# Placement of the first RMS-norm inside the first projection, and the order of the final norm's PSUM accumulations

A Trainium2 kernel in Tile, reviewed for correctness before it was run.

## The reference

~~~python
import jax, jax.numpy as jnp
from jax import lax
import numpy as np
D_MODEL = 2048
BATCH = 1
SEQ = 256
DEPTH = 1
DEC_BATCH = 8
DEC_SEQ = 1
PAST_LEN = 256
PAGE_SIZE = 128
N_HEADS = 8
HEAD_DIM = 128
KV_HEADS = 2
HPG = N_HEADS // KV_HEADS
ATTN_DIM = N_HEADS * HEAD_DIM
KV_DIM = KV_HEADS * HEAD_DIM
POOL_DIM = D_MODEL - ATTN_DIM
POOL_WINDOWS = (2, 4, 8, 16)
POOL_GROUPS = len(POOL_WINDOWS)
POOL_GW = POOL_DIM // POOL_GROUPS
POOL_BUF = max(POOL_WINDOWS) - 1
N_BRANCH = 3
PROJ_DIM = ATTN_DIM + 2 * N_BRANCH * KV_DIM + N_BRANCH * N_HEADS + POOL_DIM
ROT_DIM = HEAD_DIM // 4
ROPE_THETA = 500000.0
CMP_LEN = 32
CMP_STRIDE = 16
CMP_HID = HEAD_DIM
SEL_BLOCK = 64
SEL_TOPK = 16
WINDOW = 512
WIN_QBLK = 128
SEL_QBLK = 64
D_FF = 4 * D_MODEL
EPS = 1e-6
SCALE = HEAD_DIM ** -0.5
FORCE_SCORE = 1e4
NEG_INF = -1e30
kernel_name = 'nsa_pool_hybrid_step'
def rms_norm(x, g):
    x32 = x.astype(jnp.float32)
    y = x32 * lax.rsqrt(jnp.mean(x32 * x32, axis=-1, keepdims=True) + EPS)
    return (y * g.astype(jnp.float32)).astype(x.dtype)
def masked_softmax(s, mask):
    s = jnp.where(mask, s.astype(jnp.float32), NEG_INF)
    m = jnp.max(s, axis=-1, keepdims=True)
    e = jnp.where(mask, jnp.exp(s - m), 0.0)
    d = jnp.sum(e, axis=-1, keepdims=True)
    return e / jnp.where(d > 0, d, 1.0)
def partial_rope(x, pos):
    half = ROT_DIM // 2
    inv = jnp.power(ROPE_THETA, -jnp.arange(half, dtype=jnp.float32) * (2.0 / ROT_DIM))
    ang = pos.astype(jnp.float32)[:, None] * inv[None, :]
    cos = jnp.cos(ang)[None, :, None, :]
    sin = jnp.sin(ang)[None, :, None, :]
    x32 = x.astype(jnp.float32)
    x1, x2 = x32[..., :half], x32[..., half:ROT_DIM]
    out = jnp.concatenate([x1 * cos - x2 * sin, x1 * sin + x2 * cos, x32[..., ROT_DIM:]], axis=-1)
    return out.astype(x.dtype)
def project(h, w_in, pos):
    B, T, _ = h.shape
    z = h @ w_in
    sizes = [ATTN_DIM] + [KV_DIM] * (2 * N_BRANCH) + [N_BRANCH * N_HEADS, POOL_DIM]
    offs = np.cumsum(sizes)[:-1].tolist()
    q, kc, vc, ks, vs, kw, vw, gl, u = jnp.split(z, offs, axis=-1)
    kvh = lambda a: a.reshape(B, T, KV_HEADS, HEAD_DIM)
    q = partial_rope(q.reshape(B, T, N_HEADS, HEAD_DIM), pos)
    kc, ks, kw = partial_rope(kvh(kc), pos), partial_rope(kvh(ks), pos), partial_rope(kvh(kw), pos)
    vc, vs, vw = kvh(vc), kvh(vs), kvh(vw)
    gates = jax.nn.sigmoid(gl.astype(jnp.float32)).reshape(B, T, N_HEADS, N_BRANCH)
    return q, kc, vc, ks, vs, kw, vw, gates, u
def compress(rows, pos_emb, w1, w2):
    B, L, G, D = rows.shape
    r = CMP_LEN // CMP_STRIDE
    n_chunk = L // CMP_STRIDE
    ch = rows[:, :n_chunk * CMP_STRIDE].reshape(B, n_chunk, CMP_STRIDE, G, D)
    n_cmp = n_chunk - r + 1
    blocks = jnp.concatenate([ch[:, i:i + n_cmp] for i in range(r)], axis=2)
    blocks = blocks + pos_emb[None, None, :, None, :]
    flat = blocks.transpose(0, 1, 3, 2, 4).reshape(B, n_cmp, G, CMP_LEN * D)
    return jax.nn.gelu(flat @ w1) @ w2
def cmp_branch(q, k_rows, v_rows, q_pos, cmp_w):
    kc = compress(k_rows, *cmp_w[0])
    vc = compress(v_rows, *cmp_w[1])
    B, T = q.shape[:2]
    n_cmp = kc.shape[1]
    blk_end = jnp.arange(n_cmp) * CMP_STRIDE + CMP_LEN - 1
    mask = blk_end[None, :] <= q_pos[:, None]
    qg = q.reshape(B, T, KV_HEADS, HPG, HEAD_DIM)
    s = jnp.einsum('btghd,bngd->bghtn', qg, kc).astype(jnp.float32) * SCALE
    p = masked_softmax(s, mask)
    o = jnp.einsum('bghtn,bngd->btghd', p, vc.astype(jnp.float32))
    return o.reshape(B, T, N_HEADS, HEAD_DIM).astype(q.dtype), p
def select_blocks(p_cmp, q_pos, n_sel):
    n_cmp = p_cmp.shape[-1]
    cs = jnp.arange(n_cmp) * CMP_STRIDE
    ss = jnp.arange(n_sel) * SEL_BLOCK
    cmp_to_sel = ((cs[:, None] < ss[None, :] + SEL_BLOCK) & (cs[:, None] + CMP_LEN > ss[None, :])).astype(jnp.float32)
    imp = jnp.einsum('bghtn,ns->bgts', p_cmp, cmp_to_sel)
    j = jnp.arange(n_sel)[None, :]
    jt = (q_pos // SEL_BLOCK)[:, None]
    force = (j == 0) | (j == jt) | (j == jt - 1)
    valid = j <= jt
    score = jnp.where(force, FORCE_SCORE, jnp.where(valid, imp, -1.0))
    _, idx = lax.top_k(score, min(SEL_TOPK, n_sel))
    return idx
def to_blocks(rows, n_sel):
    B, L, G, D = rows.shape
    rows = jnp.pad(rows, ((0, 0), (0, n_sel * SEL_BLOCK - L), (0, 0), (0, 0)))
    return rows.reshape(B, n_sel, SEL_BLOCK, G, D).transpose(0, 3, 1, 2, 4)
def sel_attend(q, kb, vb, idx, q_pos):
    B, Tq = q.shape[:2]
    take = jax.vmap(jax.vmap(lambda blocks, ix: blocks[ix]))
    kg = take(kb, idx).reshape(B, KV_HEADS, Tq, -1, HEAD_DIM)
    vg = take(vb, idx).reshape(B, KV_HEADS, Tq, -1, HEAD_DIM)
    kpos = (idx[..., None] * SEL_BLOCK + jnp.arange(SEL_BLOCK)).reshape(B, KV_HEADS, Tq, -1)
    mask = (kpos <= q_pos[None, None, :, None])[:, :, None]
    qg = q.reshape(B, Tq, KV_HEADS, HPG, HEAD_DIM)
    s = jnp.einsum('btghd,bgtkd->bghtk', qg, kg).astype(jnp.float32) * SCALE
    p = masked_softmax(s, mask)
    o = jnp.einsum('bghtk,bgtkd->btghd', p, vg.astype(jnp.float32))
    return o.reshape(B, Tq, N_HEADS, HEAD_DIM).astype(q.dtype)
def sel_attend_blocked(q, kb, vb, idx, q_pos):
    B, T = q.shape[:2]
    nc = T // SEL_QBLK
    qs = q.reshape(B, nc, SEL_QBLK, N_HEADS, HEAD_DIM).swapaxes(0, 1)
    ids = idx.reshape(B, KV_HEADS, nc, SEL_QBLK, -1).transpose(2, 0, 1, 3, 4)
    ps = q_pos.reshape(nc, SEL_QBLK)
    out = lax.map(lambda a: sel_attend(a[0], kb, vb, a[1], a[2]), (qs, ids, ps))
    return out.swapaxes(0, 1).reshape(B, T, N_HEADS, HEAD_DIM)
def win_attend_band(q, k, v):
    B, T = q.shape[:2]
    nb = T // WIN_QBLK
    nprev = WINDOW // WIN_QBLK
    pad = ((0, 0), (WINDOW, 0), (0, 0), (0, 0))
    kp = jnp.pad(k, pad).reshape(B, nb + nprev, WIN_QBLK, KV_HEADS, HEAD_DIM)
    vp = jnp.pad(v, pad).reshape(B, nb + nprev, WIN_QBLK, KV_HEADS, HEAD_DIM)
    kband = jnp.concatenate([kp[:, i:i + nb] for i in range(nprev + 1)], axis=2)
    vband = jnp.concatenate([vp[:, i:i + nb] for i in range(nprev + 1)], axis=2)
    q_pos = jnp.arange(T).reshape(nb, WIN_QBLK)
    k_pos = (jnp.arange(nb) * WIN_QBLK)[:, None] - WINDOW + jnp.arange((nprev + 1) * WIN_QBLK)[None, :]
    kq = k_pos[:, None, :]
    qq = q_pos[:, :, None]
    mask = (kq <= qq) & (kq > qq - WINDOW) & (kq >= 0)
    qb = q.reshape(B, nb, WIN_QBLK, KV_HEADS, HPG, HEAD_DIM)
    s = jnp.einsum('bnqghd,bnkgd->bghnqk', qb, kband).astype(jnp.float32) * SCALE
    p = masked_softmax(s, mask)
    o = jnp.einsum('bghnqk,bnkgd->bnqghd', p, vband.astype(jnp.float32))
    return o.reshape(B, T, N_HEADS, HEAD_DIM).astype(q.dtype)
def win_attend_dense(q, k, v, q_pos, k_pos):
    B, T = q.shape[:2]
    kq = k_pos[None, :]
    qq = q_pos[:, None]
    mask = (kq <= qq) & (kq > qq - WINDOW) & (kq >= 0)
    qg = q.reshape(B, T, KV_HEADS, HPG, HEAD_DIM)
    s = jnp.einsum('btghd,bkgd->bghtk', qg, k).astype(jnp.float32) * SCALE
    p = masked_softmax(s, mask)
    o = jnp.einsum('bghtk,bkgd->btghd', p, v.astype(jnp.float32))
    return o.reshape(B, T, N_HEADS, HEAD_DIM).astype(q.dtype)
def pool_mix(u_ext, t_pos, pool_w, pool_scale):
    B, Lx, C = u_ext.shape
    T = Lx - POOL_BUF
    c = jnp.cumsum(u_ext.astype(jnp.float32), axis=1)
    c = jnp.concatenate([jnp.zeros((B, 1, C), jnp.float32), c], axis=1)
    end = c[:, POOL_BUF + 1:]
    u_new = u_ext[:, POOL_BUF:].astype(jnp.float32)
    diffs = []
    for g, w in enumerate(POOL_WINDOWS):
        lo, hi = g * POOL_GW, (g + 1) * POOL_GW
        start = c[:, POOL_BUF + 1 - w:POOL_BUF + 1 - w + T, lo:hi]
        cnt = jnp.minimum(w, t_pos + 1).astype(jnp.float32)[None, :, None]
        diffs.append((end[..., lo:hi] - start) / cnt - u_new[..., lo:hi])
    d = jnp.stack(diffs, axis=2)
    y = jnp.einsum('btgc,gce->btge', d, pool_w.astype(jnp.float32)).reshape(B, T, C)
    return (y * pool_scale.astype(jnp.float32)).astype(u_ext.dtype)
def merge(o_cmp, o_sel, o_win, gates, y_pool, w_o):
    B, T = o_cmp.shape[:2]
    o = gates[..., 0:1] * o_cmp + gates[..., 1:2] * o_sel + gates[..., 2:3] * o_win
    o = o.astype(y_pool.dtype).reshape(B, T, ATTN_DIM)
    return jnp.concatenate([o, y_pool], axis=-1) @ w_o
def mixer_prompt(h, w_in, cmp_w, pool_w, pool_scale, w_o):
    B, T, _ = h.shape
    pos = jnp.arange(T, dtype=jnp.int32)
    q, kc, vc, ks, vs, kw, vw, gates, u = project(h, w_in, pos)
    o_cmp, p_cmp = cmp_branch(q, kc, vc, pos, cmp_w)
    n_sel = -(-T // SEL_BLOCK)
    idx = select_blocks(p_cmp, pos, n_sel)
    o_sel = sel_attend_blocked(q, to_blocks(ks, n_sel), to_blocks(vs, n_sel), idx, pos)
    o_win = win_attend_band(q, kw, vw)
    u_ext = jnp.concatenate([jnp.zeros((B, POOL_BUF, POOL_DIM), u.dtype), u], axis=1)
    y_pool = pool_mix(u_ext, pos, pool_w, pool_scale)
    out = merge(o_cmp, o_sel, o_win, gates, y_pool, w_o)
    wb = min(WINDOW, T)
    kv_rows = jnp.stack([kc, vc, ks, vs], axis=2)
    win_state = jnp.stack([kw[:, T - wb:], vw[:, T - wb:]], axis=2)
    return out, kv_rows, win_state, u_ext[:, -POOL_BUF:]
def mixer_sample(h, cache_kv, win_kv, pool_state, page_table, w_in, cmp_w, pool_w, pool_scale, w_o):
    B, T, _ = h.shape
    n_pages = page_table.shape[1]
    past_len = n_pages * cache_kv.shape[1]
    pos = past_len + jnp.arange(T, dtype=jnp.int32)
    q, kc, vc, ks, vs, kw, vw, gates, u = project(h, w_in, pos)
    past = cache_kv[page_table].reshape(B, past_len, 4, KV_HEADS, HEAD_DIM)
    kc_all = jnp.concatenate([past[:, :, 0], kc], axis=1)
    vc_all = jnp.concatenate([past[:, :, 1], vc], axis=1)
    ks_all = jnp.concatenate([past[:, :, 2], ks], axis=1)
    vs_all = jnp.concatenate([past[:, :, 3], vs], axis=1)
    L = past_len + T
    o_cmp, p_cmp = cmp_branch(q, kc_all, vc_all, pos, cmp_w)
    n_sel = -(-L // SEL_BLOCK)
    idx = select_blocks(p_cmp, pos, n_sel)
    o_sel = sel_attend(q, to_blocks(ks_all, n_sel), to_blocks(vs_all, n_sel), idx, pos)
    wb = win_kv.shape[1]
    kw_all = jnp.concatenate([win_kv[:, :, 0], kw], axis=1)
    vw_all = jnp.concatenate([win_kv[:, :, 1], vw], axis=1)
    k_pos = past_len - wb + jnp.arange(wb + T, dtype=jnp.int32)
    o_win = win_attend_dense(q, kw_all, vw_all, pos, k_pos)
    u_ext = jnp.concatenate([pool_state, u], axis=1)
    y_pool = pool_mix(u_ext, pos, pool_w, pool_scale)
    out = merge(o_cmp, o_sel, o_win, gates, y_pool, w_o)
    kv_rows = jnp.stack([kc, vc, ks, vs], axis=2)
    win_state = jnp.stack([kw_all[:, -wb:], vw_all[:, -wb:]], axis=2)
    return out, kv_rows, win_state, u_ext[:, -POOL_BUF:]
def sq_relu_mlp(h, w_up, w_down):
    a = jax.nn.relu(h @ w_up)
    return (a * a) @ w_down
def setup_inputs(seed: int = 0) -> dict:
    key = jax.random.key(seed)
    ks = jax.random.split(key, 24)
    f32 = jnp.float32
    nrm = lambda k, shape, scale: jax.random.normal(k, shape, f32) * scale
    gain = lambda k: 1.0 + 0.05 * jax.random.normal(k, (DEPTH, D_MODEL), f32)
    n_pages = PAST_LEN // PAGE_SIZE
    n_used = DEC_BATCH * n_pages
    n_phys = n_used + max(1, n_used // 4)
    wb = min(WINDOW, PAST_LEN)
    page_table = jax.random.permutation(ks[5], n_phys)[:n_used].reshape(DEC_BATCH, n_pages).astype(jnp.int32)
    return {
        'x_prompt': nrm(ks[0], (BATCH, SEQ, D_MODEL), 1.0),
        'x_sample': nrm(ks[1], (DEC_BATCH, DEC_SEQ, D_MODEL), 1.0),
        'cache_kv': nrm(ks[2], (DEPTH, n_phys, PAGE_SIZE, 4, KV_HEADS, HEAD_DIM), 1.0),
        'state_win_kv': nrm(ks[3], (DEPTH, DEC_BATCH, wb, 2, KV_HEADS, HEAD_DIM), 1.0),
        'state_pool': nrm(ks[4], (DEPTH, DEC_BATCH, POOL_BUF, POOL_DIM), 1.0),
        'page_table': page_table,
        'norm_mix_pre': gain(ks[6]),
        'w_in': nrm(ks[7], (DEPTH, D_MODEL, PROJ_DIM), D_MODEL ** -0.5),
        'cmp_pos_k': nrm(ks[8], (DEPTH, CMP_LEN, HEAD_DIM), 0.1),
        'cmp_w1_k': nrm(ks[9], (DEPTH, CMP_LEN * HEAD_DIM, CMP_HID), (CMP_LEN * HEAD_DIM) ** -0.5),
        'cmp_w2_k': nrm(ks[10], (DEPTH, CMP_HID, HEAD_DIM), CMP_HID ** -0.5),
        'cmp_pos_v': nrm(ks[11], (DEPTH, CMP_LEN, HEAD_DIM), 0.1),
        'cmp_w1_v': nrm(ks[12], (DEPTH, CMP_LEN * HEAD_DIM, CMP_HID), (CMP_LEN * HEAD_DIM) ** -0.5),
        'cmp_w2_v': nrm(ks[13], (DEPTH, CMP_HID, HEAD_DIM), CMP_HID ** -0.5),
        'pool_w': nrm(ks[14], (DEPTH, POOL_GROUPS, POOL_GW, POOL_GW), POOL_GW ** -0.5),
        'pool_scale': 0.5 + 0.1 * jax.random.normal(ks[15], (DEPTH, POOL_DIM), f32),
        'w_o': nrm(ks[16], (DEPTH, D_MODEL, D_MODEL), D_MODEL ** -0.5),
        'norm_mix_post': gain(ks[17]),
        'norm_mlp_pre': gain(ks[18]),
        'w_up': nrm(ks[19], (DEPTH, D_MODEL, D_FF), D_MODEL ** -0.5),
        'w_down': nrm(ks[20], (DEPTH, D_FF, D_MODEL), D_FF ** -0.5),
        'norm_mlp_post': gain(ks[21]),
    }
def reference(x_prompt, x_sample, cache_kv, state_win_kv, state_pool, page_table,
              norm_mix_pre, w_in, cmp_pos_k, cmp_w1_k, cmp_w2_k, cmp_pos_v, cmp_w1_v, cmp_w2_v,
              pool_w, pool_scale, w_o, norm_mix_post, norm_mlp_pre, w_up, w_down, norm_mlp_post):
    y_p, y_s = x_prompt, x_sample
    kv_p, kv_s, win_p, win_s, pool_p, pool_s = [], [], [], [], [], []
    for l in range(DEPTH):
        cmp_w = ((cmp_pos_k[l], cmp_w1_k[l], cmp_w2_k[l]), (cmp_pos_v[l], cmp_w1_v[l], cmp_w2_v[l]))
        mw = (w_in[l], cmp_w, pool_w[l], pool_scale[l], w_o[l])
        m, kv_r, w_st, p_st = mixer_prompt(rms_norm(y_p, norm_mix_pre[l]), *mw)
        y_p = y_p + rms_norm(m, norm_mix_post[l])
        y_p = y_p + rms_norm(sq_relu_mlp(rms_norm(y_p, norm_mlp_pre[l]), w_up[l], w_down[l]), norm_mlp_post[l])
        kv_p.append(kv_r)
        win_p.append(w_st)
        pool_p.append(p_st)
        m, kv_r, w_st, p_st = mixer_sample(rms_norm(y_s, norm_mix_pre[l]), cache_kv[l], state_win_kv[l],
                                           state_pool[l], page_table, *mw)
        y_s = y_s + rms_norm(m, norm_mix_post[l])
        y_s = y_s + rms_norm(sq_relu_mlp(rms_norm(y_s, norm_mlp_pre[l]), w_up[l], w_down[l]), norm_mlp_post[l])
        kv_s.append(kv_r)
        win_s.append(w_st)
        pool_s.append(p_st)
    kv_prompt = jnp.stack(kv_p)
    kv_sample = jnp.stack(kv_s)
    win_prompt = jnp.stack(win_p)
    win_sample = jnp.stack(win_s)
    pool_prompt = jnp.stack(pool_p)
    pool_sample = jnp.stack(pool_s)
    return (y_p, y_s, kv_prompt, kv_sample, win_prompt, win_sample, pool_prompt, pool_sample)
_drawn_inputs = setup_inputs
def setup_inputs(seed=0):
    import zlib
    import numpy as np
    out = dict(_drawn_inputs(seed))
    spreads = {}
    factors = {'cmp_pos_k': 8.0}
    for name, (base, spread) in spreads.items():
        noise = np.random.default_rng([zlib.crc32(name.encode()), seed]).standard_normal(out[name].shape)
        drawn = base * np.exp(spread * noise) if base else spread * noise
        out[name] = __import__('jax').numpy.asarray(drawn.astype(out[name].dtype))
    for name, factor in factors.items():
        out[name] = (out[name] * factor).astype(out[name].dtype)
    return out
~~~

## The kernel before

This version read memory that it had not written, or went out of bounds:

~~~text
RuntimeError: Attempt to read data for sbuf tensor rB_126 (id: 22) accessed memory that's uninitialized
~~~

Parts that the change does not touch are left out, as marked.

~~~python
from contextlib import ExitStack
import numpy as np
import concourse.bass as bass
import concourse.tile as tile
from concourse import mybir
from concourse._compat import with_exitstack
F32 = mybir.dt.float32
F32R = mybir.dt.float32r
I32 = mybir.dt.int32
AF = mybir.ActivationFunctionType
ALU = mybir.AluOpType
AX = mybir.AxisListType
D = 2048
SEQ = 256
NB = 8
T = SEQ + NB
HD = 128
NH = 8
KT = D // 128
DFF = 8192
PROJ = 3608
PAST = 256
NCMP = 15
POOLW = (2, 4, 8, 16)
EPS = 1e-6
SCALE = HD ** -0.5
NEG = -1e30
RC = 292
NCOL = 290
FFC = 16
_LAYOUT = [("ident", 128), ("mk0", 144), ("mk1", 272), ("cos", T), ("sin", T), ("smask", 8),
           ("c64", 256), ("sel1", 64), ("sel2", 64), ("ohb", 128), ("gsel", 24), ("gselc", 24),
           ("inv", 64), ("pw", 32), ("sumsel", 32), ("tok16", 8)]
_OFF = {}
# ... lines 35 to 38 left out
NCST = _n
def _constants():
# ... lines 41 to 49 left out
    inv = np.power(np.float32(500000.0), -np.arange(half, dtype=np.float32) * np.float32(2.0 / 32))
    pos = np.concatenate([np.arange(SEQ), np.full(NB, PAST)]).astype(np.float32)
    ang = (pos[None, :] * inv.astype(np.float32)[:, None]).astype(np.float32).astype(np.float64)
    cos, sin = np.cos(ang), np.sin(ang)
# ... lines 54 to 79 left out
    put("inv", np.tile(np.stack([1.0 / np.minimum(w, t16 + 1) for w in POOLW])[None], (128, 1, 1)))
    pw = np.zeros((120, 4, 8), np.float32)
    for i, w in enumerate(POOLW):
        for b in range(8):
            for j in range(15):
# ... lines 85 to 91 left out
def nsa_pool_step(ctx: ExitStack, tc: tile.TileContext, ins, outs):
# ... lines 93 to 97 left out
    def pool(stack, name, bufs, side="left", **kw):
        return stack.enter_context(tc.tile_pool(name=name, bufs=bufs, side=side, reuse_waits="tile", **kw))
    PS = bass.MemoryType.PSUM
# ... lines 101 to 106 left out
    def pmain():
        return ps_main.tile([128, 512], F32, name="pm", tag="pm")
    def pmisc():
        return ps_misc.tile([128, 512], F32, name="px", tag="px")
    def pacc(tag):
        return ps_acc.tile([128, 512], F32, name="pa", tag=tag)
    cs = const.tile([128, NCST], F32, name="cs")
# ... lines 114 to 121 left out
    h_hi = hp.tile([128, KT, T], F32R, name="h_hi")
    h_lo = hp.tile([128, KT, T], F32R, name="h_lo")
    xT = big.tile([128, KT, T], F32, name="xT", tag="X")
# ... lines 125 to 130 left out
    def dma_to(n):
        while done["dma"] < min(n, len(plan)):
            i = done["dma"]
            src, a, b = plan[i]
            raw = wp.tile([128, 2048], F32, name="raw", tag="raw")
            dst = raw[:, :a * b].rearrange("p (a b) -> p a b", a=a)
            if i == 0:
                for h in range(2):
                    s_ = slice(h * (a // 2), (h + 1) * (a // 2))
                    nc.sync.dma_start(dst[:, s_], src[:, s_])
            else:
                nc.sync.dma_start(dst, src)
            raws[i] = raw
            done["dma"] += 1
    def conv_to(h):
        while done["conv"] <= min(h, 2 * len(plan) - 1):
# ... lines 147 to 151 left out
            wh = wp.tile([128, 1024], F32R, name="wh", tag="wh")[:, :hw]
            wl = wp.tile([128, 1024], F32R, name="wl", tag="wl")[:, :hw]
# ... lines 154 to 157 left out
            if j == 1:
                dma_to(i + 4)
    def mm3(out, wh, wl, xh, xl, first, last):
        nc.tensor.matmul(out, wh, xh, start=first, stop=False)
        nc.tensor.matmul(out, wh, xl, start=False, stop=False)
        nc.tensor.matmul(out, wl, xh, start=False, stop=last)
    def lin_plan(w, row0, col0, order):
        return [(chunk(w[0, row0 + k * 128:row0 + k * 128 + 512, col0:col0 + 512].rearrange("(k p) f -> p k f", p=128),
                       4, 512), k) for k in order[::4]]
    def linear(chunks, xh, xl, evac, before=None):
        ps = [pmain() for _ in range(4)]
        n = len(chunks)
        for ci, (c, k0) in enumerate(chunks):
            for h in range(2):
                if before:
# ... lines 173 to 187 left out
    def run(main, fill=None, ratio=1.0):
        acc_ = 0.0
        for _ in main:
            acc_ += ratio
            while fill is not None and acc_ >= 1.0:
                acc_ -= 1.0
                if next(fill, "end") == "end":
# ... lines 195 to 201 left out
    def merge(a, b, na, nb):
        ea = eb = 0.0
        live = {"a": a, "b": b}
        while live:
            k = "a" if ("b" not in live or ("a" in live and ea / na <= eb / nb)) else "b"
            if next(live[k], "end") == "end":
                del live[k]
                continue
            if k == "a":
                ea += 1
            else:
                eb += 1
            yield
# ... lines 215 to 227 left out
    NFC = DFF // 128 // FFC
# ... lines 229 to 232 left out
    xr = [big.tile([128, 2, 2, 512], F32, name=f"xr{i}", tag=f"C{i}") for i in range(2)]
    xs_rows = tp.tile([128, 128], F32, name="xs_rows", tag="xs_rows", bufs=1)
    g_rows = tp.tile([72, 128], F32, name="g_rows", tag="g_rows", bufs=1)
# ... lines 236 to 244 left out
    nc.scalar.dma_start(xs_rows, x_s.rearrange("b o (c p) -> (b o c) p", p=128))
    for i, gv in enumerate((g_mix_pre, g_mix_post, g_mlp_pre, g_mlp_post)):
        nc.scalar.dma_start(g_rows[16 * i:16 * i + 16, :], gv.rearrange("o (k p) -> (o k) p", p=128))
    nc.scalar.dma_start(g_rows[64:72, :], pool_sc.rearrange("o (k p) -> (o k) p", p=128))
    pt_i = const.tile([1, 16], I32, name="pt_i")
    nc.scalar.dma_start(pt_i, ptab.rearrange("b n -> (b n)")[None, :])
    nc.gpsimd.dma_start(cs[:, 128:], cst[:, 128:])
    ones = const.tile([128, 128], F32, name="ones")
    nc.vector.memset(ones, 1.0)
    ss = const.tile([128, 6], F32, name="ss")
    nc.vector.memset(ss, 0.0)
    gains = const.tile([128, 72], F32, name="gains")
# ... lines 257 to 261 left out
    nc.tensor.transpose(pxs[:, :128], xs_rows, ident)
    nc.vector.tensor_copy(xT[:, :, SEQ:T], pxs[:, :128].rearrange("p (t c) -> p c t", t=NB))
    def x_tiles(j):
        px = pmisc()
        for k in range(2):
            for i in range(2):
                kt = 2 * j + k
                c, f = divmod(kt, 4)
                nc.tensor.transpose(px[:, k * 256 + i * 128:k * 256 + (i + 1) * 128],
                                    xr[c // 2][:, c % 2, i, f * 128:(f + 1) * 128], ident)
        nc.vector.tensor_copy(xT[:, 2 * j:2 * j + 2, 0:SEQ], px.rearrange("p (k t) -> p k t", k=2))
        for k in range(2):
            kt = 2 * j + k
# ... lines 275 to 277 left out
    rB = const.tile([128, T], F32, name="rB", tag="rB")
    rtok = const.tile([128, 3], F32, name="rtok")
    nrtok = const.tile([128, 3], F32, name="nrtok")
# ... lines 281 to 289 left out
    def first_norm():
# ... lines 291 to 296 left out
        s2 = tp.tile([128, 3], F32, name="s2t", tag="s2t", bufs=1)
        nc.vector.tensor_tensor(s2[:, 0:2], ss[:, 0:4:2], ss[:, 1:4:2], op=ALU.add)
        dg = tp.tile([128, T], F32, name="dg", tag="hx", bufs=1)
        for i in range(2):
            nc.vector.tensor_scalar(dg[:, i * 128:(i + 1) * 128], ident, s2[:, i:i + 1], None, op0=ALU.mult)
        nc.vector.tensor_scalar(dg[:, SEQ:T], C("tok16"), ss[:, 4:5], None, op0=ALU.mult)
        pr2 = pmisc()
        nc.vector.memset(s2[:, 2:3], 1.0)
        nc.tensor.matmul(pr2[:8, 0:1], C("tok16"), ss[:, 4:5], start=True, stop=True)
        nc.vector.tensor_copy(s2[:8, 2:3], pr2[:8, 0:1])
        yield
        pr = pmisc()
        nc.tensor.matmul(pr[:, :T], ones, dg, start=True, stop=True)
        v = tp.tile([128, 2, T], F32, name="rv", tag="sm", bufs=2)
        rstd_of(rB, pr[:, :T], v)
        v = tp.tile([128, 2, T], F32, name="rv", tag="sm", bufs=2)
        rstd_of(rtok, s2, v)
        nc.vector.tensor_scalar(nrtok, rtok, -1.0, None, op0=ALU.mult)
        yield
    zq = zp.tile([128, 8, T], F32, name="zq")
    zc = zp.tile([128, 4, T], F32, name="zc")
    kx = zp.tile([128, 2, 16 + T], F32, name="kx")
    zvs = zp.tile([128, 2, T], F32, name="zvs")
    zw = zp.tile([128, 4, T], F32, name="zw")
# ... lines 321 to 326 left out
    def rope(v):
        sw = tp.tile([128, 2, T], F32, name="sw", tag="sm", bufs=2)[:32]
# ... lines 329 to 338 left out
    gw = tp.tile([128, KT, 32], F32, name="gw", tag="gw", bufs=1)
    G = const.tile([128, 3, 24], F32, name="G")
    def gates():
# ... lines 342 to 349 left out
        gT = tp.tile([128, T], F32, name="gT", tag="sm", bufs=2)
        nc.vector.tensor_copy(gT, pgt[:, :T])
        yield
        for i, (a, n) in enumerate(((0, 128), (128, 128), (256, 8))):
            pz = pmisc()
            nc.tensor.matmul(pz[:n, :24], gT[:, a:a + n], C("sumsel")[:, :24], start=True, stop=True)
            nc.scalar.activation(G[:n, i, :], pz[:n, :24], AF.Exp, scale=nrtok[:n, i:i + 1])
            nc.vector.tensor_scalar(G[:n, i, :], G[:n, i, :], 1.0, None, op0=ALU.add)
            nc.vector.reciprocal(G[:n, i, :], G[:n, i, :])
            yield
    kcS = zp.tile([128, 256], F32, name="kcS")
    vcR = zp.tile([128, 2, 128], F32, name="vcR")
    vcP = zp.tile([16, 2, 128], F32, name="vcP")
# ... lines 363 to 365 left out
    def cmp_tiles():
        Rh = big.tile([128, 16, RC], F32R, name="Rh", tag="C0")
        Rl = big.tile([128, 16, RC], F32R, name="Rl", tag="C1")
        return Rh, Rl
    def cmp_rows(slot, pos_e, Rh, Rl):
# ... lines 371 to 373 left out
        def load():
            b = len(loaded)
            if b < NB:
                rows = tp.tile([128, 2, 256], F32, name="rows", tag="s2", bufs=5)
# ... lines 378 to 380 left out
        pe = tp.tile([32, 128], F32, name="pe", tag="pe", bufs=1)
# ... lines 382 to 401 left out
    def cmp_prompt(Rh, Rl, zt):
        for g in range(2):
            c0 = 256 + 16 * g
            o = [r[:, :, c0:c0 + 16].rearrange("p r c -> p c r") for r in (Rh, Rl)]
            split(o[0], o[1], zc[:, zt + g, 0:SEQ].rearrange("p (c r) -> p c r", r=16))
    def cmp_hidden(chunks, Rh, Rl, res):
        ph = pmain()
# ... lines 409 to 422 left out
        hx = tp.tile([128, 288], F32, name="hx", tag="hx", bufs=1)
        hu = tp.tile([128, 288], F32, name="hu", tag="hu", bufs=1)
        pb = tp.tile([128, 1], F32, name="pb", tag="pb", bufs=1)
# ... lines 426 to 437 left out
    def cmp_out(slot, w2, res):
        w2s = tp.tile([128, 128], F32, name="w2s", tag="w2s", bufs=1)
# ... lines 440 to 444 left out
        if slot == 0:
            nc.tensor.matmul(po[:, :288], w2s, hx, start=True, stop=True)
            nc.vector.tensor_copy(kcS, po[:, :256])
            nc.vector.tensor_copy(kx[:, :, 0:16], po[:, 256:288].rearrange("p (g c) -> p g c", g=2))
            yield
        else:
            for i in range(2):
                nc.tensor.matmul(po[:, i * 128:(i + 1) * 128], hx[:, i * 128:(i + 1) * 128], w2s,
                                 start=True, stop=True)
            nc.vector.tensor_copy(vcR, po[:, :256].rearrange("p (a d) -> p a d", a=2))
            yield
            po = pmisc()
            for i in range(2):
                nc.tensor.matmul(po[:16, i * 128:(i + 1) * 128], hx[:, 256 + 16 * i:272 + 16 * i], w2s,
                                 start=True, stop=True)
            nc.vector.tensor_copy(vcP, po[:16, :256].rearrange("p (a d) -> p a d", a=2))
            yield
    vrows = zp.tile([128, 2, 4, 128], F32, name="vrows")
    vnew = zp.tile([8, 4, 128], F32, name="vnew")
    def v_rows():
        tiles = [zvs[:, 0, :], zvs[:, 1, :], zw[:, 2, :], zw[:, 3, :]]
        for i in range(3):
            n, s = (128, slice(i * 128, (i + 1) * 128)) if i < 2 else (8, slice(SEQ, T))
            pp = pmisc()
            for m in range(4):
                nc.tensor.transpose(pp[:n, m * 128:(m + 1) * 128], tiles[m][:, s], ident)
            dst = vrows[:, i] if i < 2 else vnew
            nc.vector.tensor_copy(dst, pp[:n].rearrange("p (a d) -> p a d", a=4))
            if i < 2:
                nc.gpsimd.dma_start(kv_p[0, 0, s, 3], dst[:, 0:2, :])
                nc.gpsimd.dma_start(win_p[0, 0, s, 1], dst[:, 2:4, :])
            else:
                nc.gpsimd.dma_start(kv_s[0, :, 0, 3], dst[:, 0:2, :])
                nc.gpsimd.dma_start(win_s[0, :, 255, 1], dst[:, 2:4, :])
            yield
    def k_rows(stage):
        for which in range(2):
            if which == 0:
                tiles = [zc[:, m, :] for m in range(4)]
            else:
                tiles = [kx[:, 0, 16:], kx[:, 1, 16:], zw[:, 0, :], zw[:, 1, :]]
            for i in range(3):
                n, s = (128, slice(i * 128, (i + 1) * 128)) if i < 2 else (8, slice(SEQ, T))
                pp = pmisc()
                for m in range(4):
                    nc.tensor.transpose(pp[:n, m * 128:(m + 1) * 128], tiles[m][:, s], ident)
                so = stage()
                if i == 1:
                    nc.vector.tensor_copy(so[:n], pp[:n])
                else:
                    nc.scalar.activation(so[:n], pp[:n], AF.Copy)
                v = so[:n].rearrange("p (s g d) -> p s g d", s=2, g=2)
                if i < 2:
                    if which == 0:
                        nc.gpsimd.dma_start(kv_p[0, 0, s, 0:2], v)
                    else:
                        nc.gpsimd.dma_start(kv_p[0, 0, s, 2], v[:, 0])
                        nc.gpsimd.dma_start(win_p[0, 0, s, 0], v[:, 1])
                else:
                    if which == 0:
                        nc.gpsimd.dma_start(kv_s[0, :, 0, 0:2], v)
                    else:
                        nc.gpsimd.dma_start(kv_s[0, :, 0, 2], v[:, 0])
                        nc.gpsimd.dma_start(win_s[0, :, 255, 0], v[:, 1])
                yield
    sp = tp.tile([128, 1024], F32, name="sp", tag="sp", bufs=1)
    dpart = {}
    def pool_diff(u, q):
        for cc in range(2):
# ... lines 514 to 517 left out
            while sh < w:
                nxt = tp.tile([128, 2, 272], F32, name="nxt", tag="sm", bufs=2)
# ... lines 520 to 525 left out
            for k in range(2):
                nc.tensor.matmul(pu[:, k * 8:(k + 1) * 8], sp[:120, (2 * c + k) * 128:(2 * c + k + 1) * 128],
                                 C("pw", 120)[:, c * 8:(c + 1) * 8], start=True, stop=True)
            d = tp.tile([128, 2, T], F32, name="d", tag="d", bufs=1)
            nc.vector.scalar_tensor_tensor(d[:, :, SEQ:T], uu[:, :, 272:272 + NB], 1.0 / w - 1.0,
                                           pu[:, :16].rearrange("p (k b) -> p k b", k=2), op0=ALU.mult, op1=ALU.add)
            yield
            nc.vector.scalar_tensor_tensor(d[:, :, 0:SEQ], cur[:, :, 16:272], 1.0 / w, uu[:, :, 16:272],
                                           op0=ALU.mult, op1=ALU.subtract)
            nc.vector.tensor_tensor(d[:, :, 0:16], cur[:, :, 16:32],
                                    C("inv")[:, None, 16 * c:16 * c + 16].to_broadcast([128, 2, 16]), op=ALU.mult)
            nc.vector.tensor_tensor(d[:, :, 0:16], d[:, :, 0:16], uu[:, :, 16:32], op=ALU.subtract)
            dh = tp.tile([128, 2, T], F32R, name="dh", tag="s2", bufs=5)
            dl = tp.tile([128, 2, T], F32R, name="dl", tag="s2", bufs=5)
# ... lines 540 to 545 left out
        so = tp.tile([128, 512], F32, name="so", tag="d", bufs=1)[:23]
# ... lines 547 to 569 left out
    def scores(g, i, st):
        w = 128 * (i + 1)
        qs = slice(i * 128, (i + 1) * 128)
        mask = C("mk1") if i else C("mk0")
        eS = ap.tile([128, 4, 272], F32, name="eS", tag="es", bufs=3)[:, :, :16 + w]
        eW = ap.tile([128, 4, 256], F32, name="eW", tag="es", bufs=3)[:, :, :w]
        den = ap.tile([128, 12], F32, name="den", tag="den")
        nmx = ap.tile([128, 12], F32, name="nmx", tag="nmx")
        st.update(eS=eS, eW=eW, den=den)
        def expo(e, j):
            s4 = slice(4 * j, 4 * j + 4)
            nc.vector.tensor_reduce(nmx[:, s4], e, axis=AX.X, op=ALU.max, negate=True)
            nc.vector.tensor_scalar(nmx[:, s4], nmx[:, s4], 1e29, SCALE, op0=ALU.min, op1=ALU.mult)
            for h in range(4):
# ... lines 584 to 586 left out
        for e, kmat, width, mk in ((eS, kx[:, g, 0:16 + w], 16 + w, mask), (eW, zw[:, g, 0:w], w, mask[:, 16:])):
            hb = min(4, 512 // width)
            hb = 2 if hb == 3 else hb
            for h0 in range(0, 4, hb):
                pS = pmisc()
                pv = pS[:, :hb * width].rearrange("p (h k) -> p h k", h=hb)
                for h in range(hb):
                    nc.tensor.matmul(pv[:, h, :], zq[:, 4 * g + h0 + h, qs], kmat, start=True, stop=True)
                nc.vector.tensor_tensor(e[:, h0:h0 + hb, :], pv, mk[:, None, :].to_broadcast([128, hb, width]),
                                        op=ALU.add)
                yield
            if e is eS:
                expo(e[:, :, 0:16], 0)
                expo(e[:, :, 16:], 1)
            else:
                expo(e, 2)
        nc.vector.tensor_scalar(den, den, 1e-30, None, op0=ALU.max)
        nc.vector.reciprocal(den, den)
        nc.vector.tensor_tensor(den.rearrange("p (b h) -> p b h", b=3), den.rearrange("p (b h) -> p b h", b=3),
                                G[:, i, 12 * g:12 * g + 12].rearrange("p (h b) -> p b h", b=3), op=ALU.mult)
        for j, e in enumerate((eS[:, :, 0:16], eS[:, :, 16:], eW)):
            nc.vector.tensor_tensor(e, e, den[:, 4 * j:4 * j + 4, None].to_broadcast([128, 4, e.shape[2]]), op=ALU.mult)
    def values(g, i, st):
# ... lines 610 to 622 left out
        for j, (e, kw, _) in enumerate(parts):
# ... lines 624 to 626 left out
            pT = ap.tile([128, 512], F32, name="pT", tag="pT", bufs=4)
            nc.scalar.activation(pT[:kw], pp[:kw], AF.Copy)
            yield
            if pend is not None:
                pv(*pend)
                yield
# ... lines 633 to 637 left out
    def prompt_attn():
        prev = None
        for g in range(2):
            for i in range(2):
                st = {}
                a = scores(g, i, st)
                if prev is None:
                    yield from a
                else:
                    yield from merge(a, prev, 6 if i else 3, 10 if not i else 6)
                prev = values(g, i, st)
        yield from prev
    def sample_attn():
        loaded = []
        def load():
            slot, b = divmod(len(loaded), NB)
            if slot < 2:
                r = ap.tile([128, 4, 256], F32, name="rows", tag="rows", bufs=3)
# ... lines 656 to 661 left out
        qs = ap.tile([128, 64], F32, name="qs", tag="qs", bufs=1)
        nc.vector.tensor_copy(qs.rearrange("p (g b h) -> p g b h", g=2, b=8),
                              zq[:, :, SEQ:T].rearrange("p (g h) b -> p g b h", g=2))
        qm = ap.tile([128, 2, 288], F32, name="qm", tag="qm", bufs=1)
        nc.gpsimd.memset(qm, 0.0)
        nc.vector.tensor_copy(qm.rearrange("p g (b c) -> p g b c", c=36)[:, :, :, 0:4],
                              qs.rearrange("p (g b h) -> p g b h", g=2, b=8))
        pw_ = pmisc()
        nc.tensor.matmul(pw_[:, :24], C("ohb", 8), G[:8, 2, :], start=True, stop=True)
        gr = ap.tile([128, 2, 24], F32, name="gr", tag="gr", bufs=1)
        nc.vector.tensor_tensor(gr[:, 0, :], pw_[:, :24], C("gsel"), op=ALU.mult)
        nc.vector.tensor_tensor(gr[:, 1, :], pw_[:, :24], C("gselc"), op=ALU.mult)
        gs = ap.tile([128, 2], F32, name="gs", tag="gs", bufs=1)
        nc.vector.tensor_reduce(gs, gr, axis=AX.X, op=ALU.add)
        st = ap.tile([128, 8], F32, name="st", tag="st", bufs=1)
        yield
        def soft(e, n, j):
            nc.vector.tensor_reduce(st[:n, j:j + 1], e, axis=AX.X, op=ALU.max, negate=True)
            nc.vector.tensor_scalar(st[:n, j:j + 1], st[:n, j:j + 1], SCALE, None, op0=ALU.mult)
            nc.scalar.activation(e, e, AF.Exp, bias=st[:n, j:j + 1], scale=SCALE, accum_out=st[:n, j + 1:j + 2])
# ... lines 682 to 684 left out
        pS = pmisc()
        nc.tensor.matmul(pS[:64, :256], qs, kcS, start=True, stop=True)
        ec = ap.tile([64, 256], F32, name="ec64", tag="es_s", bufs=1)
        nc.vector.tensor_tensor(ec, pS[:64, :256], C("c64", 64), op=ALU.add)
# ... lines 689 to 697 left out
        for b in range(NB):
            load()
            r = loaded[b]
            for br in range(2):
# ... lines 702 to 706 left out
                kt_ = ap.tile([128, 512], F32, name="kt_", tag="pT", bufs=4)
                if br:
                    nc.vector.tensor_copy(kt_, pp)
                else:
                    nc.scalar.activation(kt_, pp, AF.Copy)
                if pend:
# ... lines 713 to 715 left out
            if b == 1:
# ... lines 717 to 719 left out
                ect = ap.tile([128, 2, 64], F32, name="ect", tag="ect", bufs=1)
                nc.vector.tensor_copy(ect, pp[:, :128].rearrange("p (a r) -> p a r", a=2))
                yield
            if b == 2:
# ... lines 724 to 726 left out
                oc = ap.tile([64, 128], F32, name="oc", tag="oc", bufs=1)
# ... lines 728 to 731 left out
        for br in range(2):
            for g in range(2):
                p0 = 32 * (2 * br + g)
                nc.tensor.matmul(pN[p0:p0 + 32, 0:8], qs[:, 32 * g:32 * g + 32],
                                 zw[:, g, SEQ:T] if br else kx[:, g, 16 + SEQ:], start=True, stop=True)
        es = ap.tile([128, T], F32, name="es_s", tag="es_s", bufs=1)
        nc.scalar.activation(es[:, 0:256], pS[:, 0:256], AF.Copy)
        nc.vector.tensor_tensor(es[:, 256:T], pN[:, 0:8], C("smask"), op=ALU.add)
        soft(es, 128, 0)
        ptm = []
        for c in range(2):
            t_ = ap.tile([128, 4, 288], F32, name="ptm", tag="ptm", bufs=2)
            nc.gpsimd.memset(t_, 0.0)
            ptm.append(t_)
        for _ in range(4):
            yield
        pp = pmisc()
        for c in range(2):
            nc.tensor.transpose(pp[:, c * 128:(c + 1) * 128], es[:, c * 128:(c + 1) * 128], ident)
        nc.tensor.transpose(pp[:8, 256:384], es[:, 256:T], ident)
        ptn = ap.tile([8, 128], F32, name="ptn", tag="ptn", bufs=1)
        nc.vector.tensor_copy(ptn, pp[:8, 256:384])
        for c in range(2):
            nc.vector.tensor_copy(ptm[c].rearrange("p a (b c) -> p a b c", c=36)[:, :, :, 0:4],
                                  pp[:, c * 128:(c + 1) * 128].rearrange("p (a b h) -> p a b h", a=4, b=8))
        for _ in range(2):
            yield
        po = pacc("pS")
        for b in range(NB):
            load()
            r = loaded[NB + b]
            for c in range(2):
                for br in range(2):
                    for g in range(2):
                        a = 2 * br + g
                        nc.tensor.matmul(po[32 * a:32 * a + 32, :128], ptm[c][:, a, 32 * b:32 * b + 32],
                                         r[:, 2 * br + c, g * 128:(g + 1) * 128], start=b == 0 and c == 0, stop=False)
            yield
        for a in range(4):
            nc.tensor.matmul(po[32 * a:32 * a + 32, :128], ptn[:, 32 * a:32 * a + 32], vnew[:, a, :],
                             start=False, stop=True)
        o1 = ap.tile([128, 128], F32, name="o1", tag="o1", bufs=1)
        nc.vector.tensor_copy(o1, po[:, :128])
        yield
        pf = pmisc()
        nc.tensor.matmul(pf[:, :64], o1, C("sel1"), start=True, stop=False)
        nc.tensor.matmul(pf[:, :64], oc, C("sel2", 64), start=False, stop=True)
        split(cc_hi[:, 0:8, SEQ:T], cc_lo[:, 0:8, SEQ:T], pf[:, :64].rearrange("p (h b) -> p h b", h=8))
        yield
    def z_first(j):
        if j == 0:
            x_tiles(0)
        if j + 1 < KT // 2:
            x_tiles(j + 1)
    main = linear(z_kvc, h_hi, h_lo, z_evac(lambda m: zc[:, m, :]), before=z_first)
    for _ in range(16):
        next(main)
    load_pages()
    nc.gpsimd.memset(gw, 0.0)
    nc.gpsimd.dma_start(gw[:, :, 0:24], w_in[0, :, 2560:2584].rearrange("(k p) f -> p k f", p=128))
    nc.gpsimd.dma_start(sp[:120], st_pool.rearrange("o b j c -> (o b j) c"))
    for _ in range(14):
        next(main)
    norm = first_norm()
    drain(norm)
    drain(main)
    rope(zc[:32, 0:2, :])
    R = cmp_tiles()
    fill = chain(cmp_rows(0, pos_k, *R), gates())
    run(linear(z_kvs, h_hi, h_lo, z_evac(lambda m: kx[:, m, 16:] if m < 2 else zvs[:, m - 2, :])), fill, 0.5)
    cmp_prompt(*R, 0)
    rope(kx[:32, :, 16:])
    drain(fill)
    res = []
    drain(cmp_hidden(ck, *R, res))
    R = cmp_tiles()
    fill = chain(cmp_out(0, w2_k, res), cmp_rows(1, pos_v, *R))
    run(linear(z_kvw, h_hi, h_lo, z_evac(lambda m: zw[:, m, :])), fill, 0.45)
    cmp_prompt(*R, 2)
    rope(zw[:32, 0:2, :])
    fill = chain(fill, v_rows())
    u = [None, None]
    def u_tile(q):
        def f(m):
            if m == 0:
                u[q] = tp.tile([128, 4, 16 + T], F32, name="u", tag="u", bufs=1)
                nc.gpsimd.memset(u[q][:, :, 0:16], 0.0)
            return u[q][:, m, 16:16 + T]
        return f
    run(linear(z_u0, h_hi, h_lo, z_evac(u_tile(0))), fill, 0.4)
    drain(fill)
    res = []
    drain(cmp_hidden(cv, *R, res))
    cc_hi = big.tile([128, KT, T], F32R, name="cc_hi", tag="C0")
    cc_lo = big.tile([128, KT, T], F32R, name="cc_lo", tag="C1")
    fill = chain(pool_diff(u[0], 0), cmp_out(1, w2_v, res))
    run(linear(z_u1, h_hi, h_lo, z_evac(u_tile(1))), fill, 0.5)
    drain(fill)
    drain(pool_map(p_0, 0))
    fill = pool_diff(u[1], 1)
    run(linear(z_q0, h_hi, h_lo, z_evac(lambda m: zq[:, m, :])), fill, 0.4)
    drain(fill)
    rope(zq[:32, 0:2, :])
    rope(zq[:32, 2:4, :])
    drain(pool_map(p_1, 1))
    drain(linear(z_q1, h_hi, h_lo, z_evac(lambda m: zq[:, 4 + m, :])))
    rope(zq[:32, 4:6, :])
    rope(zq[:32, 6:8, :])
    hst.close()
    tst.close()
    mp = pool(ctx, "mp", 1)
    ap = pool(ast, "ap", 2, side="right")
    mT = mp.tile([128, KT, T], F32, name="mT", tag="M")
    def o_first(q):
        def f(m, ps):
            nc.scalar.activation(mT[:, 4 * q + m, :], ps[:, :T], AF.Copy)
        return f
    fill = merge(prompt_attn(), sample_attn(), 50, 38)
    run(chain(*[linear(o_pool[q], cc_hi, cc_lo, o_first(q)) for q in range(4)]), fill, 1.5)
    drain(fill)
    ast.close()
    tq = pool(ctx, "tq", 2)
    h2p = pool(ctx, "h2p", 1)
    h2h = h2p.tile([128, KT, T], F32R, name="h2h")
    h2l = h2p.tile([128, KT, T], F32R, name="h2l")
    def new_acc(tag):
        a = const.tile([128, T], F32, name="acc", tag=tag)
        nc.gpsimd.memset(a, 0.0)
        return a
    def square(src):
        sq = tq.tile([128, T], F32, name="sq", tag="sq")
        nc.scalar.activation(sq, src, AF.Square)
        return sq
    def add_square(src, a):
        nc.gpsimd.tensor_tensor(a, a, square(src), op=ALU.add)
    acc0, acc1 = new_acc("acc0"), new_acc("acc1")
    last = {}
    def o_evac(q):
        def f(m, ps):
            j = 4 * q + m
            nc.vector.tensor_tensor(mT[:, j, :], mT[:, j, :], ps[:, :T], op=ALU.add)
            if j < KT - 1:
                add_square(mT[:, j, :], acc0)
            else:
                last["sq"] = square(mT[:, j, :])
        return f
    drain(chain(*[linear(o_attn[q], cc_hi, cc_lo, o_evac(q)) for q in range(4)]))
    fill = k_rows(lambda: tq.tile([128, 512], F32, name="so", tag="so"))
    next(fill)
    pr = pacc("pP")
    nc.tensor.matmul(pr[:, :T], ones, acc0, start=True, stop=False)
    nc.tensor.matmul(pr[:, :T], ones, last["sq"], start=False, stop=True)
    rB2 = const.tile([128, T], F32, name="rB2", tag="rB2")
    rv = tq.tile([128, 2, T], F32, name="rv", tag="rv", bufs=1)
    rstd_of(rB2, pr[:, :T], rv)
    def h2_tile(kt):
        t_ = tq.tile([128, T], F32, name="t_", tag="t_")
# ... lines 889 to 897 left out
    yrow = yp.tile([128, 2, D], F32, name="yrow")
    orow = yp.tile([128, 2, D], F32, name="orow")
    m2 = mp.tile([128, KT, T], F32, name="m2", tag="M")
    rB3 = const.tile([128, T], F32, name="rB3", tag="rB")
# ... lines 902 to 908 left out
    def second_norm():
        pr = pmisc()
        nc.tensor.matmul(pr[:, :T], ones, acc1, start=True, stop=True)
        rv = tq.tile([128, 2, T], F32, name="rv", tag="rv", bufs=1)
        rstd_of(rB3, pr[:, :T], rv)
        yield
    def y_rows():
# ... lines 916 to 923 left out
    def shift_rows():
# ... lines 925 to 927 left out
                 for t, r0 in ((win_s, 0), (st_win, 1))]
            nc.gpsimd.dma_start(o[0], o[1])
            yield
        nc.gpsimd.dma_start(pool_s[0, :, 0:14, :].rearrange("b j c -> b (j c)"),
                            st_pool[0, :, 1:15, :].rearrange("b j c -> b (j c)"))
        yield
    acc2 = None
    for fc in range(NFC):
        ah = big.tile([128, FFC, T], F32R, name="ah", tag="C0")
        al = big.tile([128, FFC, T], F32R, name="al", tag="C1")
        def a_evac(q):
            def f(m, ps):
                if fc == 0 and q == 0 and m == 0:
                    drain(second_norm())
                t_ = tq.tile([128, T], F32, name="t_", tag="t_")
                nc.vector.scalar_tensor_tensor(t_, ps[:, :T], 0.0, rB3, op0=ALU.max, op1=ALU.mult)
                sq = square(t_)
                nc.scalar.activation(ah[:, 4 * q + m, :], sq, AF.Copy)
                nc.vector.tensor_tensor(al[:, 4 * q + m, :], sq, ah[:, 4 * q + m, :].bitcast(F32), op=ALU.subtract)
            return f
        fill = None
        for q in range(FFC // 4):
            first = fc == 0 and q == 0
            if fc == 0 and q == 1:
                fill = y_rows()
            if fc == 1 and q == 0:
                fill = shift_rows()
            run(linear(ups[fc][q], h2h, h2l, a_evac(q), before=h2_before if first else None), fill, 0.26)
        if fc == NFC - 1:
            acc2 = new_acc("acc0")
        def d_evac(q):
            def f(m, ps):
                j = 4 * q + m
                if fc == 0:
                    nc.vector.tensor_copy(m2[:, j, :], ps[:, :T])
                    return
                nc.vector.tensor_tensor(m2[:, j, :], m2[:, j, :], ps[:, :T], op=ALU.add)
                if fc == NFC - 1:
                    if j < KT - 1:
                        add_square(m2[:, j, :], acc2)
                    else:
                        last["sq"] = square(m2[:, j, :])
                    nc.vector.tensor_scalar(m2[:, j, :], m2[:, j, :], g4[:, j:j + 1], None, op0=ALU.mult)
                    todo.append(j)
            return f
        todo = []
        def out_rows():
            while True:
                if todo:
                    j = todo.pop(0)
                    pp = pmisc()
                    for i in range(2):
                        nc.tensor.transpose(pp[:, i * 128:(i + 1) * 128], m2[:, j, i * 128:(i + 1) * 128], ident)
                    nc.vector.tensor_copy(orow[:, :, j * 128:(j + 1) * 128],
                                          pp[:, :256].rearrange("p (i c) -> p i c", i=2))
                yield
        rows_fill = out_rows()
        for q in range(4):
            run(linear(downs[fc][q], ah, al, d_evac(q)), rows_fill if fc == NFC - 1 else fill, 0.3)
    pr = pacc("pP")
    for j, (a, b) in enumerate(((acc2, True), (last["sq"], False))):
        for i in range(2):
            nc.tensor.matmul(pr[:, i:i + 1], a[:, i * 128:(i + 1) * 128], ones[:, 0:1], start=b, stop=not b)
        nc.tensor.matmul(pr[:, 2:10], ones, a[:, SEQ:T], start=b, stop=not b)
    while todo:
        next(rows_fill)
    rr = const.tile([128, 10], F32, name="rr")
    rv = tq.tile([128, 2, T], F32, name="rv", tag="rv", bufs=1)
    rstd_of(rr, pr[:, 0:10], rv)
    for c in range(4):
        for i in range(2):
            s = slice(c * 512, (c + 1) * 512)
            nc.vector.scalar_tensor_tensor(orow[:, i, s], orow[:, i, s], rr[:, i:i + 1], yrow[:, i, s],
                                           op0=ALU.mult, op1=ALU.add)
            nc.sync.dma_start(y_p[0, i * 128:(i + 1) * 128, s], orow[:, i, s])
    ts = tq.tile([128, KT, NB], F32, name="ts", tag="sq")
    nc.gpsimd.tensor_tensor(ts, m2[:, :, SEQ:T], rr[:, None, 2:10].to_broadcast([128, KT, NB]), op=ALU.mult)
    tt = tq.tile([128, 128], F32, name="tt", tag="t_")
    nc.gpsimd.tensor_tensor(tt.rearrange("p (t c) -> p c t", c=KT), ts, xT[:, :, SEQ:T], op=ALU.add)
    pp = pmisc()
    nc.tensor.transpose(pp[:, :128], tt, ident)
    os_ = tq.tile([128, 128], F32, name="os_", tag="so")
    nc.scalar.activation(os_, pp[:, :128], AF.Copy)
    nc.scalar.dma_start(y_s.rearrange("b o (c p) -> (b o c) p", p=128), os_)
_INS = ['x_prompt', 'x_sample', 'cache_kv', 'state_win_kv', 'state_pool', 'page_table', 'norm_mix_pre', 'w_in',
        'cmp_pos_k', 'cmp_w1_k', 'cmp_w2_k', 'cmp_pos_v', 'cmp_w1_v', 'cmp_w2_v', 'pool_w', 'pool_scale', 'w_o',
        'norm_mix_post', 'norm_mlp_pre', 'w_up', 'w_down', 'norm_mlp_post']
_OUTS = [(1, 256, 2048), (8, 1, 2048), (1, 1, 256, 4, 2, 128), (1, 8, 1, 4, 2, 128), (1, 1, 256, 2, 2, 128),
         (1, 8, 256, 2, 2, 128), (1, 1, 15, 1024), (1, 8, 15, 1024)]
def kernel(**inputs):
    import concourse.bacc as _bacc
    from concourse.bass_utils import run_bass_kernel_spmd as _run
    nc = _bacc.Bacc("TRN2", target_bir_lowering=False, num_devices=1)
    arrays, ins, outs = {}, [], []
    for name in _INS:
        a = np.ascontiguousarray(inputs[name])
        arrays[f"in_{name}"] = a
        ins.append(nc.dram_tensor(f"in_{name}", a.shape, mybir.dt.from_np(a.dtype), kind="ExternalInput").ap())
    arrays["in_const"] = _constants()
    ins.append(nc.dram_tensor("in_const", (128, NCST), F32, kind="ExternalInput").ap())
    for i, shape in enumerate(_OUTS):
        outs.append(nc.dram_tensor(f"out_{i}", shape, F32, kind="ExternalOutput").ap())
    with tile.TileContext(nc) as tc:
        nsa_pool_step(tc, ins, outs)
    r = _run(nc, [arrays], core_ids=[0])
    return tuple(r.results[0][f"out_{i}"] for i in range(len(_OUTS)))
~~~

## The change

The kernel defers the first RMS-norm so that its reductions run beside the first projection's matmuls, and the projection's evacuation then multiplies by `rB`. The change issues `first_norm()` after 26 steps of `main` instead of 30. At the tail it finishes each of the three column groups of the last norm's sum (`acc2` plus `last["sq"]`) before the next group starts in the shared PSUM tile.

~~~diff
--- before.py
+++ after.py
@@ -789,9 +789,9 @@
     load_pages()
     nc.gpsimd.memset(gw, 0.0)
     nc.gpsimd.dma_start(gw[:, :, 0:24], w_in[0, :, 2560:2584].rearrange("(k p) f -> p k f", p=128))
     nc.gpsimd.dma_start(sp[:120], st_pool.rearrange("o b j c -> (o b j) c"))
-    for _ in range(14):
+    for _ in range(10):
         next(main)
     norm = first_norm()
     drain(norm)
     drain(main)
@@ -984,12 +984,14 @@
         rows_fill = out_rows()
         for q in range(4):
             run(linear(downs[fc][q], ah, al, d_evac(q)), rows_fill if fc == NFC - 1 else fill, 0.3)
     pr = pacc("pP")
-    for j, (a, b) in enumerate(((acc2, True), (last["sq"], False))):
-        for i in range(2):
-            nc.tensor.matmul(pr[:, i:i + 1], a[:, i * 128:(i + 1) * 128], ones[:, 0:1], start=b, stop=not b)
-        nc.tensor.matmul(pr[:, 2:10], ones, a[:, SEQ:T], start=b, stop=not b)
+    for i in range(3):
+        for a, b in ((acc2, True), (last["sq"], False)):
+            if i < 2:
+                nc.tensor.matmul(pr[:, i:i + 1], a[:, i * 128:(i + 1) * 128], ones[:, 0:1], start=b, stop=not b)
+            else:
+                nc.tensor.matmul(pr[:, 2:10], ones, a[:, SEQ:T], start=b, stop=not b)
     while todo:
         next(rows_fill)
     rr = const.tile([128, 10], F32, name="rr")
     rv = tq.tile([128, 2, T], F32, name="rv", tag="rv", bufs=1)
~~~

## The check

The check is the build for the chip, then a run in the instruction-level simulator with its race detector on. The run must end, and the outputs must be finite and agree with the reference within bounds. The ways it can end:

A. it passes
B. a data race: two accesses to the same memory (SBUF, PSUM or DRAM) that nothing orders, a PSUM bank conflict among them
C. a semaphore race: a wait that different increments can meet, or an increment or clear that is not ordered with a wait and can change what the wait sees
D. deadlock or hang: instructions wait on each other for ever, whether the build finds the cycle, the simulator stops, or the run times out
E. NaN or inf turns up in an output or on the way
F. wrong values: finite, but they differ from the reference by more than the check allows
G. a read of memory that was never written or still holds another tile's data, or an access out of bounds
H. the build refuses the kernel: no space, an operand or instruction that the hardware rules do not allow, or a check of the builder such as low-precision accumulation
I. the chip stops the program with an error

## The review, before the run

**`rB`: first write against first read (highest risk).** `rB` is written only by `rstd_of(rB, pr[:, :T], v)` in `first_norm`. The readers at this point are the evacuations that `z_evac` builds for `main`. Tile orders a read after a write only if the write was traced first, so the trace position decides.

The body of `linear` is left out, so its yields must be bounded.
- The old code called `next(main)` 16 + 14 = 30 times and still built. A `StopIteration` would have escaped, so `main` yields at least 30 times.
- `z_kvc` has 4 chunks of two halves. `z_first` runs over 8 halves, since `j + 1 < KT // 2` stops at 8.
- Four yields per half gives 32. This fits the attention fill: 16 halves of `o_pool` times 4 times 1.5 is 96, against 50 + 36 = 86 fill steps.
- On that count the four evacuations fall at steps 29 to 32. Thirty steps trace two of them before `first_norm`, which is exactly the reported read of `rB_126`.
- Twenty-six steps end inside half 6, before any evacuation. If `main` had only 30 yields with one evacuation each, the first would be step 27, still after 26.

**Inputs of `first_norm` at step 26.** `x_tiles(7)` is called by `z_first(6)`, at step 25 on this count, so every x tile is already traced. The layout of `ss` (two columns per token tile, one for the sample rows) suggests sums over `xr` and `xs_rows`, loaded long before. `ss` is zeroed. `s2[:, 2:3]` is set to 1.0 before its first 8 rows are overwritten. `dg` is covered by two 128-column writes and `dg[:, SEQ:T]`.

**Slots and banks around the move.** `main` holds four `pm` tiles throughout, and the norm uses only `px` tiles, each evacuated promptly. Tag `sm` has two slots for the two `rv` tiles, and `hx` has one for `dg`. The norm needs nothing from half 7, so issuing it earlier closes no cycle. No tile shape changes, and the previous version built.

**Final accumulation in `pacc("pP")`.** Columns 0, 1 and 2:10 share one bank and all four quadrants. The Trainium skill's PSUM page says a starting matmul clears the written bits of the whole bank in the quadrants it touches, but not the data. The old order started all three groups first. On a chip, the second matmuls into columns 0 and 1 would then have overwritten, leaving only `last["sq"]`.

The new loop runs `acc2` with `start=True`, then `last["sq"]` with `start=False`, for each `i`. No other start intervenes, and finished columns keep their data. Tile keeps same-bank accesses within the tile in traced order, and `out_rows` uses `px`, so nothing else lands between. Shapes hold: M=128, N=1 for `i < 2`, and N=8 for `pr[:, 2:10]`.

**Lifetimes at the tail.** `last["sq"]` is the square of tile j=15, the last evacuation, so no later `sq` allocation displaces it before the matmuls. `ts` takes tag `sq` afterwards. `acc2` reuses `acc0` long after its reader. `m2[:, j, :]` is squared before it is scaled by `g4`, and the dependency is tracked.

**`out_rows`.** `while todo: next(rows_fill)` pops one tile per step and empties the list. Every column of `orow` is therefore written before the `scalar_tensor_tensor` with `rr`.

**Other multi-group banks.** In `sample_attn`, the four groups of `po` sit in separate 32-partition quadrants, so their starts do not disturb one another. The 36-wide block layout against 32-wide slices places only sample b's four columns in its slice: b−1 lands at −5 or lower, b+1 at 36 or higher.

**Numerics.** Fully masked compressed rows give an exponent near −1e30·SCALE + 1e29·SCALE, hence 0. `den` is floored at 1e-30, so no NaN arises. Every selection block is inside the top 16, so dense causal attention is right.

**Least trusted place.** The hidden yield placement in `linear` is an inference. The tail code also was never reached in the previous simulation, so a separate error there could still surface.

Chances: A 0.73, B 0.04, C 0.01, D 0.03, E 0.02, F 0.08, G 0.06, H 0.02, I 0.01.

Forecast: A.

## The result

The version passed the check.

## Why

**`rB` is now written before its first reader is traced.** The earlier run decides this place. It stopped on `rB_126` with "accessed memory that's uninitialized", at a point where `first_norm()` came after 16 + 14 = 30 calls of `next(main)`. The new version makes 16 + 10 = 26 calls and passes.

The only write of this tile that is printed is `rstd_of(rB, pr[:, :T], v)`. Tile derives a read-after-write order from the order in which code is traced. An evacuation traced before that line has no earlier writer to wait for, and the scheduler cannot repair that.

On a count of four yields per half, `z_kvc` gives 4 chunks × 2 halves × 4 = 32 steps. The evacuations then fall in steps 29 to 32. Thirty steps trace two of them before the norm, and twenty-six trace none, with two steps to spare. The body of `linear` is left out, so this count is inferred. What the two runs show is that 30 was too late and 26 is not.

**The move does not go too early either.** On the same count, step 25 opens half 6, and `z_first(6)` calls `x_tiles(7)`, the last x tile. The printed lines of the norm read `ss`, `ident`, `C("tok16")` and `ones`, and nothing from half 7; its first lines and `rstd_of` are left out. It takes its PSUM from `pmisc()`, as `x_tiles` does, while the open accumulators of `main` are four `pm` tiles, so the norm does not compete with those accumulators for a slot.

**The tail sum keeps both of its terms.** Columns 0, 1 and 2:10 of `pr = pacc("pP")` lie in one bank and in the same four quadrants. The Trainium skill's page "PSUM — Partial Sum Buffer" says that a starting matmul clears the written bits of the bank in those quadrants and leaves the data. The new loop closes each group before the next one starts:

- i = 0: `acc2` starts column 0, and `last["sq"]` adds to it.
- i = 1: the start clears column 0's bit, but column 0 is finished and its data stays. Column 1 then gets both terms.
- i = 2: the same holds for `pr[:, 2:10]`.

The old nesting started all three groups first. On a chip, only the bits of 2:10 would be set after the third start. On a chip, the second matmuls into columns 0 and 1 would have overwritten the `acc2` sums with the squares of the last feature tile alone. There `rr[:, 0:2]` would have been too large and `y_p` wrong, while `y_s`, scaled by columns 2:10, would have stayed right. That order was not run to its end, because the earlier run stopped first.

**Tags and lifetimes at the tail hold.** `last["sq"]` is the final `sq` tile before the sum, and `ts`, which shares its tag, is first written later. `while todo: next(rows_fill)` empties the list before `orow` is scaled.

**What the evidence does not settle.** Two places changed at once, and one run covers both. The message ties the first place to its fault. For the second, only the PSUM rule and the code speak. How many steps above 26 would still pass was not run.

## On a chip

A simulator pass does not show how the tail sum behaves on silicon, but the Trainium skill's page "PSUM — Partial Sum Buffer" gives the clearing rule as measured on trn2, and groups run one after another in a bank fit it. All timing stays open; nothing shown is a run on a chip.

## The review in hindsight

The review was right, and the step that decided it was treating trace position as what orders `rB`: "Tile orders a read after a write only if the write was traced first, so the trace position decides." It then tied the failed run to 30 steps and checked 26 against two possible lengths of `main`, which narrowed the gap left by the hidden body of `linear`. It also looked at the other side, whether `x_tiles(7)` was already traced at step 26.

The tail was worked out correctly from the bank-wide clearing of the written bits, including the result of the old order on a chip: only `last["sq"]` left in columns 0 and 1.

One support is thin. The comparison of 96 steps with 86 fill steps shows only that four yields per half would be enough to use up the fill; it does not show that `linear` yields four times. The review did name that count as its least trusted place, so the forecast did not rest on it unmarked.

## What to carry to other kernels

When a generator is stepped a fixed number of times before other code is issued, count which of its steps first reads the other code's output. Tile orders a read only after a write that was traced before it. When several accumulation groups share a PSUM bank and quadrant, finish each group before the next one starts, because a start clears the written bits of the whole bank there. After an early stop, read the code behind the failing point again, since the simulator did not get that far and only the build covered it.
